# A change to a kernel

A Trainium2 kernel in raw Bass. Each change is traced through the code before it is run; then its result is given, and at the end why.

## The inputs

From the reference program:

~~~python
D_MODEL = 2048
BATCH = 1
SEQ = 512
DEPTH = 1
MIX_W = D_MODEL
POOL_W = MIX_W // 4
POOL_WINDOWS = (2, 4, 8, 16)
POOL_GROUP = POOL_W // len(POOL_WINDOWS)
GLA_W = MIX_W // 4
GLA_HEADS = 4
GLA_DV = GLA_W // GLA_HEADS
GLA_DK = GLA_DV // 2
GLA_RANK = 16
GLA_GATE_NORM = 16.0
GLA_CHUNK = 64
NSA_W = MIX_W // 2
NSA_HEAD_DIM = 64
NSA_HEADS = NSA_W // NSA_HEAD_DIM
NSA_GROUPS = 4
NSA_KV_W = NSA_GROUPS * NSA_HEAD_DIM
CMP_BLOCK = 32
CMP_STRIDE = 16
CMP_HIDDEN = 256
SLC_BLOCK = 64
N_SELECT = 16
WINDOW = 512
NSA_QBLOCK = 32
FORCE_BONUS = 100.0
FFN_HIDDEN = -(-8 * D_MODEL // (3 * 256)) * 256
EPS = 1e-6
IN_SIZES = (
    POOL_W,
    GLA_HEADS * GLA_DK,
    GLA_HEADS * GLA_DK,
    GLA_W,
    GLA_W,
    GLA_RANK,
    NSA_W,
    NSA_KV_W, NSA_KV_W,
    NSA_KV_W, NSA_KV_W,
    NSA_KV_W, NSA_KV_W,
    NSA_HEADS * 3,
)
IN_W = sum(IN_SIZES)
kernel_name = 'hybrid_pool_gla_nsa_block'
_drawn_inputs = setup_inputs
def setup_inputs(seed: int = 0) -> dict:
    key = jax.random.key(seed)
    ks = jax.random.split(key, 20)
    f32 = jnp.float32
    nrm = lambda k, shape, scale: jax.random.normal(k, shape, f32) * scale
    L, D = DEPTH, D_MODEL
    return {
        'x': nrm(ks[0], (BATCH, SEQ, D), 1.0),
        'c': nrm(ks[1], (BATCH, D), 1.0),
        'norm_mix_gain': 1.0 + nrm(ks[2], (L, D), 0.05),
        'norm_ffn_gain': 1.0 + nrm(ks[3], (L, D), 0.05),
        'w_mod': nrm(ks[4], (L, D, 6 * D), 0.5 * D ** -0.5),
        'b_mod': nrm(ks[5], (L, 6 * D), 0.02),
        'w_in': nrm(ks[6], (L, D, IN_W), D ** -0.5),
        'w_out': nrm(ks[7], (L, MIX_W, D), MIX_W ** -0.5),
        'pool_w': nrm(ks[8], (L, len(POOL_WINDOWS), POOL_GROUP, POOL_GROUP), POOL_GROUP ** -0.5),
        'pool_scale': 1.0 + nrm(ks[9], (L, POOL_W), 0.1),
        'gla_w_gk_up': nrm(ks[10], (L, GLA_RANK, GLA_HEADS * GLA_DK), GLA_RANK ** -0.5),
        'gla_b_gk': nrm(ks[11], (L, GLA_HEADS * GLA_DK), 0.02),
        'gla_norm_gain': 1.0 + nrm(ks[12], (L, GLA_DV), 0.05),
        'nsa_q_gain': 1.0 + nrm(ks[13], (L, NSA_HEAD_DIM), 0.05),
        'nsa_k_gain': 1.0 + nrm(ks[14], (L, 3, NSA_HEAD_DIM), 0.05),
        'nsa_cmp_pos': nrm(ks[15], (L, 2, CMP_BLOCK, NSA_HEAD_DIM), 0.02),
        'nsa_cmp_w1': nrm(ks[16], (L, 2, CMP_BLOCK * NSA_HEAD_DIM, CMP_HIDDEN), (CMP_BLOCK * NSA_HEAD_DIM) ** -0.5),
        'nsa_cmp_w2': nrm(ks[17], (L, 2, CMP_HIDDEN, NSA_HEAD_DIM), CMP_HIDDEN ** -0.5),
        'w_ffn_in': nrm(ks[18], (L, D, 2 * FFN_HIDDEN), D ** -0.5),
        'w_ffn_out': nrm(ks[19], (L, FFN_HIDDEN, D), FFN_HIDDEN ** -0.5),
    }
def setup_inputs(seed=0):
    import zlib
    import numpy as np
    out = dict(_drawn_inputs(seed))
    spreads = {}
    factors = {'norm_mix_gain': 4.135,
     'norm_ffn_gain': 3.877,
     'pool_scale': 4.072,
     'gla_w_gk_up': 3.573,
     'gla_b_gk': 38.889,
     'gla_norm_gain': 8.0,
     'nsa_q_gain': 8.0,
     'nsa_k_gain': 8.0,
     'nsa_cmp_pos': 34.26}
    for name, (base, spread) in spreads.items():
        noise = np.random.default_rng([zlib.crc32(name.encode()), seed]).standard_normal(out[name].shape)
        drawn = base * np.exp(spread * noise) if base else spread * noise
        out[name] = jnp.asarray(drawn.astype(out[name].dtype))
    for name, factor in factors.items():
        out[name] = (out[name] * factor).astype(out[name].dtype)
    return out
~~~

## The kernel

This version passes the check below. Parts that the changes do not touch are left out, as marked.

~~~python
from contextlib import ExitStack
import numpy as np
import concourse.bass as bass
from concourse import mybir
P = 128
D = 2048
S = 512
T = S // P
KD = D // P
U = 512
FFN = -(-8 * D // (3 * 256)) * 256
FG = FFN // (4 * P)
# ... lines 13 to 26 left out
SPLIT = 4
# ... lines 28 to 34 left out
class Chain:
# ... lines 36 to 43 left out
    def leave(self, count):
        assert self.n - self.start == self.per, (self.n - self.start, self.per)
        self.n, self.off = self.start + count * self.per, 0
def layer_kernel(nc, xt, wstream, mstream, vecs, rows, tabs, cmp_tab, up, pool_w, w1, w2, out):
    with ExitStack() as ctx:
# ... lines 49 to 51 left out
        def at(name, shape, dt=F32, offset=None):
            size = int(np.prod(shape[1:])) * 4
            if offset is None:
# ... lines 55 to 59 left out
        whi = at("whi", [P, SPLIT, U], F32R)
        wlo = at("wlo", [P, SPLIT, U], F32R)
        ident = at("ident", [P, P])
        ones = at("ones", [P, P])
        vec = at("vec", [P, V_END])
        cact = at("cact", [P, KD])
# ... lines 66 to 97 left out
        hmH = at("hmH", [P, KD, S], F32R, abase)
        hmL = at("hmL", [P, KD, S], F32R, abase + KD * S * 4)
        xT = at("xT", [P, KD, S], F32, pbase)
        xsq = at("xsq", [P, 2, S], F32, pbase + KD * S * 4)
        xvar = at("xvar", [P, S], F32, pbase + (KD + 2) * S * 4)
        xrstd = at("xrstd", [P, S], F32, pbase + (KD + 3) * S * 4)
# ... lines 104 to 165 left out
        ps = ctx.enter_context(nc.psum_tensor("ps", [P, 8, U], F32))
        raw_landed = [sem(f"raw_landed{i}") for i in range(4)]
        mod_landed = [sem(f"mod_landed{i}") for i in range(4)]
        pre_landed = [sem(f"pre_landed{i}") for i in range(8)]
        mod_scaled, mod_pool, kc_saved = (sem(n) for n in ("mod_scaled", "mod_pool", "kc_saved"))
        unit_hi, unit_ready, unit_used = sem("unit_hi"), sem("unit_ready"), sem("unit_used")
        dve_steps = sem("dve_steps")
        tile_done, proj_saved = sem("tile_done"), sem("proj_saved")
        x_landed, small_landed = [sem(f"x_landed{i}") for i in range(4)], sem("small_landed")
        act_own, dve_own = sem("act_own"), sem("dve_own")
        sq_ready, sq_summed, var_ready, std_ready = sem("sq_ready"), sem("sq_summed"), sem("var_ready"), sem("std_ready")
        xn_ready = sem("xn_ready")
        cact_ready = sem("cact_ready")
        mod_used, mod_summed, hm_ready = sem("mod_used"), sem("mod_summed"), sem("hm_ready")
        mod_pe, mod_read, hm_full, hm_hi = (sem(n) for n in ("mod_pe", "mod_read", "hm_full", "hm_hi"))
# ... lines 181 to 192 left out
        kc_hi, kc_lo, k_zeroed, rq_ready, pool_own = (sem(n) for n in (
            "kc_hi", "kc_lo", "k_zeroed", "rq_ready", "pool_own"))
        s_psum, s_saved, p_ready, pt_psum, pt_saved, pv_done = (sem(n) for n in (
            "s_psum", "s_saved", "p_ready", "pt_psum", "pt_saved", "pv_done"))
        cs_psum, cs_ready, cp_ready, cpt_psum, cpt_saved, cpv_done, o_read, o_saved = (sem(n) for n in (
            "cs_psum", "cs_ready", "cp_ready", "cpt_psum", "cpt_saved", "cpv_done", "o_read", "o_saved"))
        m_psum, m_hi, m_lo, mixed = sem("m_psum"), sem("m_hi"), sem("m_lo"), sem("mixed")
        x1_landed, x1_ready, x1_sq, x1_summed, u_ready, f_var, f_std, f_v, f_hi, f_ready = (sem(n) for n in (
            "x1_landed", "x1_ready", "x1_sq", "x1_summed", "u_ready", "f_var", "f_std", "f_v", "f_hi", "f_ready"))
        gate_done, gate_saved, up_saved, h_hi, h_lo, y_done, y_added = (sem(n) for n in (
            "gate_done", "gate_saved", "up_saved", "h_hi", "h_lo", "y_done", "y_added"))
        stored = sem("stored")
        block = ctx.enter_context(nc.Block())
        U_N, U_OUT, U_FFN = 28, UNITS_IN, UNITS_IN + UNITS_OUT
        def block_units(i):
            return 8 if i == 3 else KD
        def block_start(i):
# ... lines 210 to 219 stand in the diff
        NU = len(units)
        PREP_AT = (9, 13, 17, 21, 25, 29)
        s_users = []
        for n in range(NU):
            s_users.append(("unit", n))
            if (n - 3) // 32 + 1 < G and (n - 3) % 32 in PREP_AT and n >= 3:
                s_users.append(("prep", 6 * ((n - 3) // 32 + 1) + PREP_AT.index((n - 3) % 32)))
        s_place = {user: i for i, user in enumerate(s_users)}
        def s_bank(user):
            return s_place[user] % 3
        def prep_bank(g, step):
            return (4, 5, 6, 7, 2, 3)[step] if g == 0 else s_bank(("prep", 6 * g + step))
        POOL_ROWS = (3, 5, 2, 0, 3, 5, 4, 0, 3, 5, 4, 2, 4, 5, 3, 0)
        MOD_SUMS_IN = (95, 104, 114, 120)
        MOD_COUNT = (2, 4, 2, 0, 1, 4, 3, 0, 0, 2, 3, 2, 2, 3, 0, 0, 0, 0, 0, 0)
        MOD_WITH = [range(68 + sum(MOD_COUNT[:i]), 68 + sum(MOD_COUNT[:i + 1])) for i in range(20)]
        @block.sync
        def _(sp):
            def load_units(j, slot, wait=True):
                if wait:
                    sp.wait_ge(unit_ready, 2 * j - 6)
                sp.dma_start(raw[:, 2 * slot:2 * slot + 2, :].rearrange("p a b -> p (a b)"),
                             wstream[bass.ds(j * P, P), :]).then_inc(raw_landed[slot], 16)
            def load_mod(m, slot, wait=True, shared=None):
                if wait:
                    sp.wait_ge(mod_used, m - 3)
                    if shared is not None:
                        sp.wait_ge(shared, m - 3)
                sp.dma_start(modw[:, slot, :], mstream[bass.ds(m * P, P), :]).then_inc(mod_landed[slot], 16)
            sp.dma_start(vec[:, :], vecs).then_inc(small_landed, 16)
            sp.dma_start(ident[:, :], tabs[:, 0:P]).then_inc(small_landed, 16)
            sp.dma_start(ones[:, :], tabs[:, P:2 * P]).then_inc(small_landed, 16)
            for n in range(4):
                sp.dma_start(xT[:, 4 * n:4 * n + 4, :].rearrange("p a b -> p (a b)"),
                             xt[:, 4 * n * S:(4 * n + 4) * S]).then_inc(x_landed[n], 16)
            def load_pre(m):
                if m >= 8:
                    sp.wait_ge(mod_used, m - 7)
                    sp.wait_ge(mod_pe, m - 7)
                    sp.wait_ge(mod_pool, m - 7)
                sp.dma_start(pre_tile(m), mstream[m * P:(m + 1) * P, :]).then_inc(pre_landed[m % 8], 16)
            for m in range(8):
                load_pre(m)
            for m in range(8, 64):
                load_pre(m)
# ... lines 265 to 273 stand in the diff
            load_units(56, 0)
            load_units(57, 1)
            sp.wait_ge(c_hid, 2)
            for m in range(64, 68):
                load_mod(m, m % 4)
            for j in range(58, 78):
                load_units(j, j % 4)
                for m in MOD_WITH[j - 58]:
                    load_mod(m, m % 4)
            with sp.Fori(0, 6) as i:
                for s in range(4):
                    load_mod(4 * i + 96 + s, s)
            sp.wait_ge(mod_used, 120)
            for m in range(120, 124):
                load_mod(m, m % 4)
            with sp.Fori(0, 7) as i:
                for s in range(4):
                    load_units(4 * i + 78 + s, (s + 2) % 4)
                    load_mod(8 * i + 124 + 2 * s, 2 * s % 4)
                    load_mod(8 * i + 125 + 2 * s, (2 * s + 1) % 4)
            for j in range(106, 124):
                load_units(j, j % 4)
# ... lines 296 to 298 left out
            with sp.Fori(0, (UNITS // 2 - 124) // 4) as i:
                for s in range(4):
                    load_units(4 * i + 124 + s, s)
            for j in range(124 + (UNITS // 2 - 124) // 4 * 4, UNITS // 2):
                load_units(j, j % 4)
# ... lines 304 to 308 left out
        def _(pool):
            def low_parts(first, stop):
                with pool.Fori(first, stop) as i:
                    for r in range(8):
                        s = r % SPLIT
                        pool.wait_ge(unit_hi, 8 * i + r + 1)
                        nc.gpsimd.tensor_tensor(wlo[:, s, :], raw[:, r, :], whi[:, s, :].bitcast(F32),
                                                ALU.subtract).then_inc(unit_ready, 1)
            TT = nc.gpsimd.tensor_tensor
            def low_part(u):
                pool.wait_ge(unit_hi, u + 1)
                TT(wlo[:, u % SPLIT, :], raw[:, u % 8, :], whi[:, u % SPLIT, :].bitcast(F32),
                   ALU.subtract).then_inc(unit_ready, 1)
            def add_scaled(m):
                q, d = m // 8, m % 8
                if d == 0 and q >= 2:
                    pool.wait_ge(mod_summed, q - 1)
                pool.wait_ge(mod_scaled, m + 1)
                src = pre_tile(m)[:, P:U]
                if d == 0:
                    ins = nc.gpsimd.tensor_copy(pacc2[q % 2][:, :], src)
                else:
                    pool.wait_ge(mod_pool, m)
                    ins = TT(pacc2[q % 2][:, :], pacc2[q % 2][:, :], src, ALU.add)
                ins.then_inc(mod_pool, 1)
            for m in range(64):
# ... lines 335 to 341 stand in the diff
                low_part(u)
            def gains(g):
                if g:
                    pool.wait_ge(n_tr, 6 * g)
                q_gain = row[:, R_QG:R_QG + DH].unsqueeze(1).to_broadcast([P, T * R, DH])
                for a in range(2):
                    TT(qn[:, :, :, a, :].rearrange("p t r d -> p (t r) d"),
                       q_tok[:, g, :, :].rearrange("p t (r d) -> p (t r) d", d=DH), q_gain, ALU.mult)
                for b in range(2):
                    k_gain = row[:, R_KG + (1 + b) * DH:R_KG + (2 + b) * DH].unsqueeze(1).to_broadcast([P, T, DH])
                    for a in range(2):
                        ins = TT(kn[:, :, (2 * b + a) * DH:(2 * b + a + 1) * DH],
                                 kv_tok[b][:, :, g * DH:(g + 1) * DH], k_gain, ALU.mult)
                ins.then_inc(n_qk, 1)
            own = Chain(pool, pool_own)
            def mod_row(n):
# ... lines 358 to 361 left out
                scal = cact[:, 2 * d + e:2 * d + e + 1].to_broadcast([P, U])
                acc = pmod[q - 12][:, :]
                if d == 0 and e == 0:
                    own(TT(acc, src, scal, ALU.mult))
                    return
                own(TT(src, src, scal, ALU.mult))
                ins = TT(acc, acc, src, ALU.add)
# ... lines 369 to 383 left out
            pool.wait_ge(mod_read, 13)
# ... lines 385 to 403 left out
        def _(pe):
            def passes(acc, xa, xb, wa, wb, x_stationary, first, last):
                for n, (xo, wo) in enumerate(((xa, wa), (xb, wa), (xa, wb))):
                    lhs, rhs = (xo, wo) if x_stationary else (wo, xo)
                    ins = nc.tensor.matmul(acc, lhs, rhs, start=first and n == 0, stop=last and n == 2)
                return ins
            def token_block(u0, xH, xL, nk, bank, free, after, shifted):
                for k in range(nk):
                    s = k % SPLIT
                    pe.wait_ge(unit_ready, u0 + (k + 1))
                    for t in range(T):
# ... lines 415 to 418 left out
                        tok = slice(t * P, (t + 1) * P)
                        ins = passes(ps[:, bank + t, :], xH[:, k, tok], xL[:, k, tok], whi[:, s, :], wlo[:, s, :],
                                     True, k == 0, k == nk - 1)
                        if t == T - 1:
                            ins.then_inc(unit_used, 1)
                        elif k == nk - 1:
                            ins.then_inc(tile_done, 1)
                    after(k)
            def value_block(u0, after):
                for j in range(8):
                    s = j % SPLIT
                    pe.wait_ge(unit_ready, u0 + (j + 1))
                    for kk in range(2):
                        k = 2 * j + kk
                        for c in range(2):
                            if k == 0:
                                pe.wait_ge(proj_saved, 12 + c + 1)
                            col = slice((2 * kk + c) * P, (2 * kk + c + 1) * P)
                            ins = passes(ps[:, c, :], hmH[:, k, :], hmL[:, k, :], whi[:, s, col], wlo[:, s, col],
                                         False, k == 0, k == KD - 1)
                            if k == KD - 1 and c == 0:
                                ins.then_inc(tile_done, 1)
# ... lines 441 to 494 stand in the diff
                                     stop=j < 1, skip_group_check=True)
                pe.wait_ge(mod_pool, 8 * q + 8)
                for j in range(3):
                    ins = nc.tensor.matmul(acc[:, 1 + j:2 + j], pacc2[q % 2][:, j * P:(j + 1) * P], ones[:, 0:1],
                                           start=False, stop=True, skip_group_check=True)
                ins.then_inc(mod_summed, 1)
            def sum_squares(k):
# ... lines 502 to 518 stand in the diff
                for j in range(4):
                    ins = nc.tensor.matmul(ps[:, bank, j:j + 1], macc[:, j * P:(j + 1) * P], ones[:, 0:1],
                                           start=True, stop=True)
                ins.then_inc(mod_summed, 1)
            def sum_pool_columns(bank):
                pe.wait_ge(mod_used, 120)
                for i in range(3):
                    for j in range(4):
                        ins = nc.tensor.matmul(ps[:, bank, 4 * i + j:4 * i + j + 1], pmod[i][:, j * P:(j + 1) * P],
                                               ones[:, 0:1], start=True, stop=True)
                ins.then_inc(mod_summed, 3)
            def gate_inputs():
                pe.wait_ge(gla_const, 16 * 5)
                pe.wait_ge(act_gla, 1)
                pe.wait_ge(proj_saved, 4)
                pe.wait_ge(kc_saved, 2)
                pe.wait_ge(xs_shift, 2)
                pe.wait_ge(mod_read, 9)
# ... lines 537 to 544 left out
            def level_part(l, n):
# ... lines 546 to 554 left out
                for c in range(4):
                    tok = slice((2 * (n // 2) + c // 2) * P, (2 * (n // 2) + c // 2 + 1) * P)
# ... lines 557 to 593 left out
            def pool_windows(g):
# ... lines 595 to 597 left out
                u_g = slice(g * P, (g + 1) * P)
# ... lines 599 to 624 left out
            def beside(n):
                if n == 0:
                    gate_inputs()
                elif n < 5:
                    level_part(0, n - 1)
                elif 10 <= n < 38:
                    level_part(1 + (n - 10) // 4, (n - 10) % 4)
                elif n == 39:
                    decayed_keys()
                elif 40 <= n < 44:
                    linear_attention(n - 40)
                elif 48 <= n < 52:
                    pool_windows(n - 48)
                elif 52 <= n < 56:
                    pool_mix(n - 52)
                elif 66 <= n < 74:
                    compress(0, 2 * (n - 66))
                elif n == 75:
                    pe.wait_ge(c_hsaved, 1)
                    pe.wait_ge(w2_landed, 16)
                    for m in range(2):
                        ins = nc.tensor.matmul(ps[:, 6, 0:DH], hid[:, m, :], w2s[:, 0, m, :], start=m == 0, stop=m == 1)
                    ins.then_inc(c_out, 1)
                elif n == 78:
                    pe.wait_ge(c_dve, 1)
                    nc.tensor.transpose(ps[:, 7, 0:P], kcn[:, :, :].rearrange("p a b -> p (a b)"),
                                        ident[:, :]).then_inc(c_out, 1)
                elif 79 <= n < 87:
                    compress(1, 2 * (n - 79))
                elif 88 <= n < 92:
                    g = n - 88
                    pe.wait_ge(c_act, g + 1)
                    pe.wait_ge(c_dve, 2)
                    for m in range(2):
                        ins = nc.tensor.matmul(ps[:, 6 + g % 2, 0:DH], hrep[:, m, :], w2s[:, 1, m, :],
                                               start=m == 0, stop=m == 1)
                    ins.then_inc(c_out, 1)
                elif n in MOD_SUMS_IN:
                    if n == MOD_SUMS_IN[0]:
                        pe.wait_ge(c_saved, 1)
                    sum_columns(8 + MOD_SUMS_IN.index(n), 7)
            for i in range(8):
                if i == 3:
                    value_block(block_start(3), lambda k: beside(KD * 3 + k))
                else:
                    token_block(block_start(i), hmH, hmL, KD, 0, lambda t: (proj_saved, 20 if i == 4 and t else 4 * i + t + 1),
                                after=lambda k: beside(KD * i + k), shifted=i == 4)
# ... lines 672 to 675 left out
            def prep(g, step):
                bank = prep_bank(g, step)
                if step == 0:
                    pe.wait_ge(n_qk, g + 1)
                if g == 0 and step >= 4:
                    pe.wait_ge(proj_saved, 36)
                if g:
                    s_free(("prep", 6 * g + step))
                for i in range(4):
                    if step < 2:
                        src = kn[:, i, step * P:(step + 1) * P]
                    else:
                        src = qn[:, step - 2, i, :, :].rearrange("p a d -> p (a d)")
# ... lines 689 to 705 left out
            def cmp_scores(tile):
# ... lines 707 to 711 left out
                key = slice(g * NCMP, (g + 1) * NCMP)
# ... lines 713 to 745 left out
            for step in range(6):
                prep(0, step)
# ... lines 748 to 776 left out
            def weight_unit(u, s, bank, kq, xH, xL, nk, ready=None):
                pe.wait_ge(unit_ready, u + 1)
                for kk in range(4):
                    k = 4 * kq + kk
                    if ready is not None:
                        pe.wait_ge(*ready(k))
                    col = slice(kk * P, (kk + 1) * P)
                    ins = passes(ps[:, bank, :], xH[:, k, :], xL[:, k, :], whi[:, s, col], wlo[:, s, col],
                                 False, k == 0, k == nk - 1)
                ins.then_inc(unit_used, 1)
            def norm_sum(c):
                pe.wait_ge(x1_sq, c + 1)
                nc.tensor.matmul(ps[:, 7, :], ones[:, :], x1sq[:, c % 2, :], start=c == 0,
                                 stop=c == KD - 1).then_inc(x1_summed, 1)
            for c in range(KD):
                if c >= 4:
                    pe.wait_ge(x1_ready, c - 3)
                for kq in range(4):
                    weight_unit(U_OUT + 4 * c + kq, kq, c % 4, kq, mixH, mixL, KD,
# ... lines 796 to 806 left out
            for kq in range(4):
                for p in range(3):
                    for b in range(2):
                        n = 6 * kq + 2 * p + b
                        weight_unit(U_FFN + n, n % 4, 2 * p + b, kq, hfH, hfL, KD, hf_ready)
                        if n in (4, 20):
                            sum_columns({4: 22, 20: 23}[n], 6)
            pe.wait_ge(mod_read, 25)
            for b in range(2):
                for kq in range(4):
                    weight_unit(U_FFN + 24 + 4 * b + kq, kq, 6 + b, kq, hfH, hfL, KD)
            def gate_tile(u, n, p):
                pe.wait_ge(gate_saved, n - 1)
                for kq in range(4):
                    weight_unit(u + kq, kq, 2 * (p % 2), kq, hfH, hfL, KD)
            def up_tile(u, n, p):
                pe.wait_ge(up_saved, n - 1)
                for kq in range(4):
                    weight_unit(u + kq, kq, 2 * (p % 2) + 1, kq, hfH, hfL, KD)
# ... lines 826 to 830 left out
            with pe.Fori(0, FG - 1) as j:
                base = U_FFN + 32 + UNITS_FFN * j
                gate_tile(base, 4 * j + 4, 0)
                down_tiles(base + 4, j)
                pe.wait_ge(up_saved, 4 * j + 3)
                nc.tensor.matmul(ps[:, 1, 0:P], ident[:, :], ones[:, :], start=True, stop=True)
                up_tile(base + 20, 4 * j + 4, 0)
                for p in range(1, 4):
                    gate_tile(base + 24 + 8 * (p - 1), 4 * j + (4 + p), p)
                    up_tile(base + 28 + 8 * (p - 1), 4 * j + (4 + p), p)
            down_tiles(UNITS - 16, FG - 1)
        @block.scalar
        def _(act):
            A = nc.scalar.activation
            def split(rounds, first, stop):
                for k in range(first, stop):
                    if k % 2 == 0:
                        act.wait_ge(raw_landed[k % 8 // 2], 16 * rounds + 16 * (k // 8 + 1))
                    act.wait_ge(unit_used, 8 * rounds + (k + 1))
# ... lines 850 to 863 stand in the diff
                A(part, part, ACT.Copy, scale=cact[:, 2 * (m % 8):2 * (m % 8) + 1]).then_inc(mod_scaled, 1)
            def hm_high(k):
                act.wait_ge(hm_full, k + 1)
# ... lines 867 to 875 stand in the diff
                hm_high(k)
            for dst, src in ((ptab[:, :, :].rearrange("p a b -> p (a b)"), tabs[:, 2 * P:14 * P]),
                             (gmask[:, :, :].rearrange("p a b -> p (a b)"), tabs[:, 14 * P:22 * P]),
# ... lines 879 to 885 stand in the diff
                else:
                    act.wait_ge(unit_used, used(25))
                A(qkT[:, c, :], ps[:, c, :], ACT.Copy, scale=DH ** -0.5 if c < 2 else 1.0).then_inc(proj_saved, 1)
            split(0, 29, 30)
            act.wait_ge(unit_used, used(26))
            A(lgT[0:64, :], ps[0:64, 4, :], ACT.Copy).then_inc(act_gla, 1)
            split(0, 30, 31)
            for c in range(2):
                if c == 0:
                    act.wait_ge(tile_done, 4)
                else:
                    act.wait_ge(unit_used, used(28))
                for a in range(2):
                    ins = A(xs[0:64, 0, 2 * c + a, 0:S], ps[a * 64:(a + 1) * 64, 5 + c, :], ACT.Copy)
                ins.then_inc(kc_saved, 1)
            split(0, 31, 32)
            def high(u):
                if u % 2 == 0:
                    act.wait_ge(raw_landed[u % 8 // 2], 16 * (u // 8 + 1))
                act.wait_ge(unit_used, u + 1)
                A(whi[:, u % SPLIT, :], raw[:, u % 8, :], ACT.Copy).then_inc(unit_hi, 1)
            def save_tile(i, t):
                if t < (1 if i == 3 else 3):
                    act.wait_ge(tile_done, tiles_before(i) + t + 1)
                else:
                    act.wait_ge(unit_used, used(block_start(i + 1)))
# ... lines 912 to 932 left out
            def beside(n):
# ... lines 934 to 936 left out
                elif n == 1:
# ... lines 938 to 941 left out
                elif n in (7, 8, 11, 15, 19, 23, 27):
# ... lines 943 to 945 left out
                elif n == 31:
# ... lines 947 to 950 left out
                elif n == 39:
# ... lines 952 to 955 left out
                elif 40 <= n < 44:
# ... lines 957 to 963 left out
                elif n == 46:
                    act.wait_ge(var_ready, 2)
                    A(rstd[:, :], ss[:, :], ACT.Sqrt).then_inc(std_ready, 1)
                elif 48 <= n < 52:
# ... lines 968 to 972 left out
                elif 52 <= n < 56:
# ... lines 974 to 979 left out
                elif n == 74:
                    compress_hidden(0)
                    act.dma_start(w1s[:, :, :].rearrange("p a b -> p (a b)"), w1[1]).then_inc(w1_landed, 16)
                elif n == 76:
                    act.wait_ge(var_ready, 3)
                    A(rstd[:, 0:1], ss[:, 0:1], ACT.Sqrt).then_inc(std_ready, 1)
                elif n == 79:
                    act.wait_ge(c_out, 2)
                    A(kcT[:, :], ps[:, 7, 0:P], ACT.Copy).then_inc(c_dve, 1)
                elif n == 87:
# ... lines 990 to 992 left out
                elif 88 <= n < 92:
# ... lines 994 to 1003 left out
                elif n == 102:
                    act.wait_ge(qk_var, 1)
                    A(rk[:, :, :], rk[:, :, :], ACT.Sqrt).then_inc(qk_std, 1)
                elif n == 121:
                    act.wait_ge(qk_var, 2)
                    A(rq[:, 0, :], rq[:, 0, :], ACT.Sqrt).then_inc(qk_std, 1)
            for i in range(8):
                last = block_units(i) - 1
                for k in range(last + 1):
# ... lines 1013 to 1019 left out
                    if i == 3:
                        beside(KD * i + 2 * k)
                        beside(KD * i + 2 * k + 1)
                    else:
                        beside(KD * i + k)
# ... lines 1025 to 1027 left out
            def first_high(step):
                act.wait_ge(n_tr, step + 1)
                dst = kA[0][:, step, :] if step < 2 else qs[0][:, step - 2, :]
                A(dst, ps[:, prep_bank(0, step), :], ACT.Copy).then_inc(n_hi, 1)
# ... lines 1032 to 1045 left out
            for step in range(6):
                first_high(step)
            A(kcA[:, :], kcT[:, :], ACT.Copy).then_inc(kc_hi, 1)
            exps(0)
            for n in range(NU + 3):
# ... lines 1051 to 1061 left out
                if n == 16:
                    act.wait_ge(qk_var, 3)
                    A(rq[:, 1, :], rq[:, 1, :], ACT.Sqrt).then_inc(qk_std, 1)
# ... lines 1065 to 1081 left out
            for c in range(KD):
                split((U_OUT + 4) // 8, 4 * c, 4 * c + 1)
                if c:
                    square(c - 1)
                split((U_OUT + 4) // 8, 4 * c + 1, 4 * c + 4)
            square(KD - 1)
            act.wait_ge(f_var, 1)
            A(ps[:, 7, :], fvar[:, :], ACT.Sqrt).then_inc(f_std, 1)
# ... lines 1090 to 1103 left out
            for n in range(6):
                split(FIRST, n, n + 1)
                hf_high(4 + 2 * n)
                hf_high(5 + 2 * n)
            split(FIRST, 6, 19)
            A(gsil[:, 0, :], ps[:, 0, :], ACT.Silu).then_inc(gate_saved, 1)
            split(FIRST, 19, 21)
            A(gsil[:, 1, :], ps[:, 2, :], ACT.Silu).then_inc(gate_saved, 1)
            h_high(0, 0)
            split(FIRST, 21, 23)
# ... lines 1114 to 1116 left out
            split(FIRST, 23, 25)
            h_high(2, 2)
            split(FIRST, 25, 28)
            act.wait_ge(up_saved, 2)
            A(gsil[:, 1, :], ps[:, 6, :], ACT.Silu).then_inc(gate_saved, 1)
            split(FIRST, 28, 32)
            h_high(3, 3)
            with act.Fori(0, FG - 1) as j:
                rounds = 6 * j + (U_FFN + 36) // 8
                split(rounds, 0, 4)
                gate_act(4 * j + 4, 0)
                split(rounds, 4, 24)
                h_high(4 * j + 4, 0)
                for p in range(1, 4):
                    split(rounds, 24 + 8 * (p - 1), 28 + 8 * (p - 1))
                    gate_act(4 * j + (4 + p), p)
                    split(rounds, 28 + 8 * (p - 1), 32 + 8 * (p - 1))
                    h_high(4 * j + (4 + p), p)
            split(UNITS // 8 - 1, 0, 12)
        @block.vector
        def _(dve):
            own = Chain(dve, dve_own)
            V = nc.vector
            V.memset(rstd[:, :], 0.0).then_inc(unit_used, SPLIT)
            V.memset(macc[:, :], 0.0).then_inc(mod_read, 1)
            dve.wait_ge(mod_read, 1)
            def mod_step(q, d, e):
                src, scal = modw[:, d % 4, e * U:(e + 1) * U], cact[:, 2 * d + e:2 * d + e + 1]
# ... lines 1145 to 1155 left out
                    dve.wait_ge(mod_used, 8 * q + (d + 1))
            def add_mod(q):
                for d in range(8):
                    mod_step(q, d, 0)
                    mod_step(q, d, 1)
            def pre_mod(q, inside=None):
                acc = pacc[q % 2]
                if q >= 2:
                    dve.wait_ge(mod_summed, q - 1)
                for d in range(8):
                    m = 8 * q + d
                    dve.wait_ge(pre_landed[m % 8], 16 * (m // 8 + 1))
                    src, scal = pre_tile(m)[:, U:2 * U], cact[:, 2 * d + 1:2 * d + 2]
                    if d == 0:
                        ins = V.tensor_scalar(acc[:, :], src, scal, None, ALU.mult)
                    else:
                        ins = V.scalar_tensor_tensor(out=acc[:, :], in0=src, scalar=scal, in1=acc[:, :],
# ... lines 1173 to 1179 stand in the diff
                V.tensor_tensor(modc[:, 4 * q:4 * q + 4], ps[:, 7, 4 * (q % 2):4 * (q % 2) + 4],
                                vec[:, V_B + 4 * q:V_B + 4 * q + 4], ALU.add).then_inc(mod_read, 1)
                dve.wait_ge(mod_read, q + 2)
            def modulate_rows(kq):
                own(V.scalar_tensor_tensor(out=acol[:, 4 * kq:4 * kq + 4], in0=modc[:, 8 * kq + 4:8 * kq + 8], scalar=1.0,
                                           in1=vec[:, V_GMIX + 4 * kq:V_GMIX + 4 * kq + 4], op0=ALU.add, op1=ALU.mult))
                dve.wait_ge(xn_ready, 4 * kq + 4)
                for k in range(4 * kq, 4 * kq + 6):
                    if k < 4 * kq + 4:
                        V.tensor_scalar(xT[:, k, :], xT[:, k, :], acol[:, k:k + 1], modc[:, 8 * kq + k % 4:8 * kq + k % 4 + 1],
                                        ALU.mult, ALU.add).then_inc(hm_full, 1)
                    if k >= 4 * kq + 2:
                        dve.wait_ge(hm_hi, k - 1)
                        V.tensor_tensor(hmL[:, k - 2, :], xT[:, k - 2, :], hmH[:, k - 2, :].bitcast(F32),
                                        ALU.subtract).then_inc(hm_ready, 1)
            def normalise_rows(kq):
                dve.wait_ge(std_ready, 1)
                for k in range(4 * kq, 4 * kq + 4):
                    V.tensor_tensor(xT[:, k, :], xT[:, k, :], xrstd[:, :], ALU.mult).then_inc(xn_ready, 1)
# ... lines 1199 to 1201 left out
            own(V.tensor_scalar(xvar[:, :], ps[:, 0, :], 1.0 / D, EPS, ALU.mult, ALU.add))
            V.reciprocal(xvar[:, :], xvar[:, :]).then_inc(var_ready, 1)
            pre_mod(1, lambda: pre_columns(0))
            normalise_rows(0)
            for kq in range(1, 4):
                def last_rows():
                    pre_columns(2 * kq - 1)
                    modulate_rows(kq - 1)
                pre_mod(2 * kq, last_rows)
                normalise_rows(kq)
                pre_mod(2 * kq + 1, lambda: pre_columns(2 * kq))
# ... lines 1213 to 1219 left out
            def finish_mod(q, bank):
                dve.wait_ge(mod_summed, q + 1)
                V.tensor_tensor(modc[:, bass.ds(32 + 4 * (q - 8), 4)], ps[:, bank, 0:4],
                                vec[:, bass.ds(V_B + 32 + 4 * (q - 8), 4)], ALU.add).then_inc(mod_read, 1)
                dve.wait_ge(mod_read, q + 2)
# ... lines 1225 to 1244 left out
            for step in (1, 2, 4, 8, 16, 32, 64):
                a = bb[cur][:, :, :].rearrange("p f (t s) -> p (f t) s", t=T)
                b = bb[1 - cur][:, :, :].rearrange("p f (t s) -> p (f t) s", t=T)
                V.tensor_tensor(b[:, :, step:P], a[:, :, step:P], a[:, :, 0:P - step], ALU.add)
                own(V.tensor_copy(b[:, :, 0:step], a[:, :, 0:step]))
# ... lines 1250 to 1322 left out
            V.tensor_scalar(ss[:, :], ss[:, :], 1.0 / P, EPS, ALU.mult, ALU.add).then_inc(var_ready, 1)
            dve.wait_ge(std_ready, 2)
# ... lines 1325 to 1342 left out
            for v in range(2):
# ... lines 1344 to 1349 left out
                if v == 0:
# ... lines 1351 to 1354 left out
                    V.tensor_scalar(ss[:, 0:1], ss[:, 0:1], 1.0 / DH, EPS, ALU.mult, ALU.add).then_inc(var_ready, 1)
                    dve.wait_ge(std_ready, 3)
# ... lines 1357 to 1407 left out
            def first_low(step):
                bank = prep_bank(0, step)
                dve.wait_ge(n_hi, step + 1)
                if step < 2:
                    V.tensor_tensor(kB[0][0:64, step, :], ps[0:64, bank, :],
                                    kA[0][0:64, step, :].bitcast(F32), ALU.subtract).then_inc(n_lo, 1)
                else:
                    low = qs[0][64:128, step - 2, :]
                    V.tensor_tensor(low, ps[64:128, bank, :], low.bitcast(F32), ALU.subtract).then_inc(n_lo, 1)
            def prep_parts(g, step):
                bank = prep_bank(g, step)
                dve.wait_ge(n_tr, 6 * g + step + 1)
                if step == 0 and g >= 2:
                    dve.wait_ge(s_psum, 32 * (g - 1))
                    dve.wait_ge(cs_psum, T * (g - 1))
                high = kA[g % 2][:, step, :] if step < 2 else qs[g % 2][:, step - 2, :]
                own(V.tensor_copy(high, ps[:, bank, :]))
                if step < 2:
                    V.tensor_tensor(kB[g % 2][0:64, step, :], ps[0:64, bank, :],
                                    kA[g % 2][0:64, step, :].bitcast(F32), ALU.subtract).then_inc(n_lo, 1)
                else:
                    low = qs[g % 2][64:128, step - 2, :]
# ... lines 1430 to 1470 left out
            for step in range(6):
                first_low(step)
# ... lines 1473 to 1515 left out
            def finish_pool_mod(bank):
                dve.wait_ge(mod_summed, 15)
                V.tensor_tensor(modc[:, 48:60], ps[:, bank, 0:12], vec[:, V_B + 48:V_B + 60], ALU.add).then_inc(mod_read, 3)
                dve.wait_ge(mod_read, 16)
            dve.wait_ge(x1_landed, 16 * 4)
            for c in range(KD):
                dve.wait_ge(unit_used, used(U_OUT + 4 * (c + 1)))
# ... lines 1523 to 1564 left out
            for p in range(4):
                dve.wait_ge(unit_used, used(U_FFN + (20 + 2 * p if p < 3 else 32)))
                hidden(p, p, 2 * p + 1)
                hidden_low(p, p)
            def add_down(g, used_at):
                for d in range(KD):
                    dve.wait_ge(unit_used, used_at + (d + 1))
# ... lines 1572 to 1575 left out
            with dve.Fori(0, FG - 1) as j:
                base = used(U_FFN + 32) + UNITS_FFN * j
                add_down(j, base + 4)
                for p in range(4):
                    dve.wait_ge(unit_used, base + (24 + 8 * p))
# ... lines 1581 to 1583 left out
def shape_tables():
# ... lines 1585 to 1587 left out
    for w in POOL_WINDOWS:
        inside = (s_ <= t_) & (s_ > t_ - w)
        own = (s_ == t_).astype(np.float32)
        bands += [inside / np.minimum(t_ + 1, w) - own, inside / w - own, (s_ - P > t_ - w) / w]
    masks = [s_ == t_]
    for h in LEVELS:
        masks.append((s_ // (2 * h) == t_ // (2 * h)) & (s_ % (2 * h) < h) & (t_ % (2 * h) >= h))
    away = s_ + (S - P) - np.arange(S)[None, :]
    away = np.where(away >= 0, away, FAR)
    tabs = np.concatenate([np.eye(P), np.ones((P, P))] + bands + masks + [away], axis=1).astype(np.float32)
# ... lines 1598 to 1604 left out
def lay_out(a):
# ... lines 1606 to 1613 left out
    for kq in range(4):
        units[7 * kq:7 * kq + 4] = qk[4 * kq:4 * kq + 4]
        for k in range(4):
            units[7 * kq + 4, :, k * 64:(k + 1) * 64] = narrow[4 * kq + k]
        units[7 * kq + 5:7 * kq + 7] = pairs(kc[4 * kq:4 * kq + 4])
    n = 28
    for c in (0, 1024, 1536, None, 3600, 4112, 2064, 2576):
        part = pairs(vc) if c is None else k_tiles(w_in[:, c:c + U])
# ... lines 1622 to 1631 left out
    parts += [tile[kq:kq + 1] for kq in range(4) for p in range(3) for tile in (gate[p], up[p])]
# ... lines 1633 to 1637 left out
    parts.append(down(FG - 1))
# ... lines 1639 to 1662 left out
def kernel(**inputs):
    import concourse.bacc as bacc
    from concourse.bass_utils import run_bass_kernel_spmd
    arrays = {n: np.ascontiguousarray(v) for n, v in lay_out({k: np.asarray(v) for k, v in inputs.items()}).items()}
    nc = bacc.Bacc("TRN2", target_bir_lowering=False, num_devices=1)
    args = {n: nc.dram_tensor("in_" + n, v.shape, mybir.dt.from_np(v.dtype), kind="ExternalInput").ap()
            for n, v in arrays.items()}
    y = nc.dram_tensor("out_y", (D, S), F32, kind="ExternalOutput").ap()
    layer_kernel(nc, out=y, **args)
    r = run_bass_kernel_spmd(nc, [{"in_" + n: v for n, v in arrays.items()}], core_ids=[0])
    return r.results[0]["out_y"].T.reshape(1, S, D)
~~~

## The check

Each version is built for the chip and then run in the instruction-level simulator with its race detector on. The run must end, and the outputs must be finite and agree with the reference within bounds. A version can fail by a data race, a semaphore race, a deadlock, NaN or inf, wrong values, a read of memory that it has not written, or a refusal by the build. The simulator fills memory that was never written with NaN and refuses most reads of bytes that still belong to an earlier tile. The race detector takes semaphore waits and drains, with what follows from them, as order. Queue order serves between TensorE's matmuls and transposes, except in the row-tile case below; on another engine it does not order a compute instruction's write after an earlier compute instruction's read, whatever the distance. It also counts as data races, when nothing orders them, two engines on one PSUM bank and 32-partition quadrant, reads included; two matmuls from different row tiles of one tiling mode into one bank and quadrant; and two Pool instructions in which different Q7 cores both read or both write the same 16 partitions, the cores being counted from each operand's start partition. A wait on an engine's compute instruction covers its earlier compute instructions. Most reads of SBUF or PSUM bytes last written under another tensor's name are refused, padding included.

## Change 1, to the kernel above

~~~diff
--- before.py
+++ after.py
@@ -210,10 +210,17 @@
             return U_N + KD * i - (8 if i > 3 else 0)
         def tiles_before(i):
             return 4 + 3 * i - (2 if i > 3 else 0)
-        STEP_UNIT = {16 * (u // 7 + 1) + (4, 6, 8, 11, 13, 15, 17)[u % 7]: u for u in range(20)}
-        STEP_SPLIT = {step + 2: u + 4 for step, u in STEP_UNIT.items() if step + 2 < 64}
-        STEP_SPLIT.update({10 + u: u for u in range(4)})
-        UNIT_LOADS = (8, 10, 14, 18, 22, 26, 35, 40, 44, 49, 53, 57, 60)
+        def piece_step(u, p):
+            return 16 * (u // 7 + 1) + 5 + (4 * (u % 7) + p) * 16 // 28
+        STEP_PIECES = {}
+        for u in range(21):
+            for p in range(4):
+                STEP_PIECES.setdefault(piece_step(u, p), []).append((u, p))
+        LATE_PIECES = [(u, p) for u in range(28) for p in range(4) if u >= 21 or piece_step(u, p) >= 64]
+        SPLIT_STEP = [10 + u for u in range(4)] + [piece_step(u, 3) + 3 for u in range(24)]
+        STEP_SPLIT = {step: u for u, step in enumerate(SPLIT_STEP) if step < 64}
+        FIRST_SPLITS = len(STEP_SPLIT)
+        UNIT_LOADS = [SPLIT_STEP[2 * j] + 2 for j in range(14) if SPLIT_STEP[2 * j] + 2 < 64]
         def pre_tile(m):
             return modw[:, m % 8, :] if m % 8 < 4 else modx[:, m % 8 - 4, :]
         units = [(g, t, r, b) for g in range(G) for t in range(T) for r in range(R) for b in range(2)]
@@ -265,9 +272,8 @@
                 if m in UNIT_LOADS:
                     j = UNIT_LOADS.index(m)
                     load_units(j, j % 4, wait=j >= 4)
-            load_units(13, 1)
-            load_units(14, 2)
-            load_units(15, 3)
+            for j in range(len(UNIT_LOADS), 16):
+                load_units(j, j % 4)
             with sp.Fori(0, 10) as i:
                 for s in range(4):
                     load_units(4 * i + 16 + s, s)
@@ -335,7 +341,7 @@
                 add_scaled(m)
                 if m in STEP_SPLIT:
                     low_part(STEP_SPLIT[m])
-            for u in range(23, 32):
+            for u in range(FIRST_SPLITS, 32):
                 low_part(u)
             low_parts(4, U_OUT // 8)
             for u in range(U_OUT // 8 * 8, U_OUT):
@@ -441,54 +447,36 @@
                     ins.then_inc(unit_used, 1)
                     after(2 * j)
                     after(2 * j + 1)
-            def first_unit(u):
+            def first_piece(u, p):
                 kq, i, s = u // 7, u % 7, u % SPLIT
-                pe.wait_ge(unit_ready, u + 1)
-                if u == 0:
+                if p == 0:
+                    pe.wait_ge(unit_ready, u + 1)
+                if u == 0 and p == 0:
                     pe.wait_ge(var_ready, 1)
                 if i < 4:
-                    k = 4 * kq + i
-                    pe.wait_ge(hm_ready, k + 1)
-                    for c in range(4):
-                        col = slice(c * P, (c + 1) * P)
-                        ins = passes(ps[:, c, :], hmH[:, k, :], hmL[:, k, :], whi[:, s, col], wlo[:, s, col],
-                                     False, k == 0, k == KD - 1)
-                        if k == KD - 1 and c < 3:
-                            ins.then_inc(tile_done, 1)
+                    k, col, acc = 4 * kq + i, slice(p * P, (p + 1) * P), ps[:, p, :]
+                    signals = k == KD - 1 and p < 3
                 elif i == 4:
-                    for k in range(4 * kq, 4 * kq + 4):
-                        col = slice((k % 4) * 64, (k % 4) * 64 + 64)
-                        ins = passes(ps[0:64, 4, :], hmH[:, k, :], hmL[:, k, :], whi[:, s, col], wlo[:, s, col],
-                                     False, k == 0, k == KD - 1)
+                    k, col, acc = 4 * kq + p, slice(p * 64, p * 64 + 64), ps[0:64, 4, :]
+                    signals = False
                 else:
-                    for kk in range(2):
-                        k = 4 * kq + 2 * (i - 5) + kk
-                        for c in range(2):
-                            col = slice((2 * kk + c) * P, (2 * kk + c + 1) * P)
-                            ins = passes(ps[:, 5 + c, :], hmH[:, k, :], hmL[:, k, :], whi[:, s, col], wlo[:, s, col],
-                                         False, k == 0, k == KD - 1)
-                            if k == KD - 1 and c == 0:
-                                ins.then_inc(tile_done, 1)
-                ins.then_inc(unit_used, 1)
-            def keep_busy(count):
-                for n in range(count):
-                    nc.tensor.matmul(ps[64:128, 4, 0:P], ones[:, 0:64], ones[:, :], start=True, stop=True,
-                                     skip_group_check=True)
-            def modulate(q, beside=None):
-                acc = ps[:, 7, 4 * (q % 2):4 * (q % 2) + 4]
-                if q:
-                    pe.wait_ge(mod_read, q + 1)
-                for d in range(8):
-                    m = 8 * q + d
-                    pe.wait_ge(pre_landed[m % 8], 16 * (m // 8 + 1))
-                    nc.tensor.matmul(acc[:, 0:1], pre_tile(m)[:, 0:P], cact[:, 2 * d:2 * d + 1], start=d == 0, stop=False,
-                                     skip_group_check=True).then_inc(mod_pe, 1)
-                    if beside is not None:
-                        beside(d)
-                    elif m in STEP_UNIT:
-                        first_unit(STEP_UNIT[m])
-                    else:
-                        keep_busy(6 if m < 16 else 3)
+                    k, col, acc = 4 * kq + 2 * (i - 5) + p // 2, slice(p * P, (p + 1) * P), ps[:, 5 + p % 2, :]
+                    signals = k == KD - 1 and p % 2 == 0
+                pe.wait_ge(hm_ready, k + 1)
+                ins = passes(acc, hmH[:, k, :], hmL[:, k, :], whi[:, s, col], wlo[:, s, col], False, k == 0, k == KD - 1)
+                if signals:
+                    ins.then_inc(tile_done, 1)
+                if p == 3:
+                    ins.then_inc(unit_used, 1)
+            def quarter_sums(q):
+                return ps[:, 7, 4 * (q % 2):4 * (q % 2) + 4]
+            def mod_column(m):
+                q, d = m // 8, m % 8
+                pe.wait_ge(pre_landed[m % 8], 16 * (m // 8 + 1))
+                nc.tensor.matmul(quarter_sums(q)[:, 0:1], pre_tile(m)[:, 0:P], cact[:, 2 * d:2 * d + 1], start=d == 0,
+                                 stop=False, skip_group_check=True).then_inc(mod_pe, 1)
+            def sum_quarter(q):
+                acc = quarter_sums(q)
                 pe.wait_ge(mod_used, 8 * q + 8)
                 for j in range(4):
                     nc.tensor.matmul(acc[:, j:j + 1], pacc[q % 2][:, j * P:(j + 1) * P], ones[:, 0:1], start=False,
@@ -502,17 +490,27 @@
                 pe.wait_ge(sq_ready, k + 1)
                 nc.tensor.matmul(ps[:, 0, :], ones[:, :], xsq[:, k % 2, :], start=k == 0,
                                  stop=k == KD - 1).then_inc(sq_summed, 1)
-            def square_pair(d):
-                sum_squares(2 * d)
-                sum_squares(2 * d + 1)
             pe.wait_ge(small_landed, 48)
             pe.wait_ge(cact_ready, 1)
-            modulate(0, square_pair)
-            modulate(1)
-            for q in range(2, 8):
-                modulate(q)
-            for u in range(20, 28):
-                first_unit(u)
+            for m in range(64):
+                q, d = m // 8, m % 8
+                if q and d == 3:
+                    pe.wait_ge(mod_read, q + 1)
+                    for n in range(m - 3, m + 1):
+                        mod_column(n)
+                elif q == 0 or d > 3:
+                    mod_column(m)
+                if q == 0:
+                    sum_squares(2 * d)
+                    sum_squares(2 * d + 1)
+                for u, p in STEP_PIECES.get(m, ()):
+                    first_piece(u, p)
+                if q and d == 1:
+                    sum_quarter(q - 1)
+            for n, (u, p) in enumerate(LATE_PIECES):
+                if n == 4:
+                    sum_quarter(7)
+                first_piece(u, p)
             def sum_columns(q, bank):
                 pe.wait_ge(mod_used, 8 * q + 8)
                 pe.wait_ge(mod_read, q + 1)
@@ -850,14 +848,12 @@
                     A(whi[:, k % SPLIT, :], raw[:, k % 8, :], ACT.Copy).then_inc(unit_hi, 1)
             act.wait_ge(small_landed, 48)
             A(cact[:, :], vec[:, V_C:V_C + KD], ACT.Silu).then_inc(cact_ready, 1)
-            for k in range(KD):
+            def square_x(k):
                 if k % 4 == 0:
                     act.wait_ge(x_landed[k // 4], 16)
                 if k >= 2:
                     act.wait_ge(sq_summed, k - 1)
                 A(xsq[:, k % 2, :], xT[:, k, :], ACT.Square).then_inc(sq_ready, 1)
-            act.wait_ge(var_ready, 1)
-            A(xrstd[:, :], xvar[:, :], ACT.Sqrt).then_inc(std_ready, 1)
             def scale_rows(m):
                 act.wait_ge(pre_landed[m % 8], 16 * (m // 8 + 1))
                 part = pre_tile(m)[:, P:U]
@@ -867,9 +863,16 @@
                 A(hmH[:, k, :], xT[:, k, :], ACT.Copy).then_inc(hm_hi, 1)
             act.wait_ge(cact_ready, 1)
             for m in range(64):
+                if m < 8:
+                    square_x(2 * m)
+                    square_x(2 * m + 1)
                 scale_rows(m)
-                if m >= 16 and 2 <= m % 16 < 6:
-                    hm_high(4 * (m // 16 - 1) + m % 16 - 2)
+                if m == 11:
+                    act.wait_ge(var_ready, 1)
+                    A(xrstd[:, :], xvar[:, :], ACT.Sqrt).then_inc(std_ready, 1)
+                if m >= 16 and m % 16 in (3, 4):
+                    hm_high(4 * (m // 16 - 1) + 2 * (m % 16) - 6)
+                    hm_high(4 * (m // 16 - 1) + 2 * (m % 16) - 5)
                 if m in STEP_SPLIT:
                     split(0, STEP_SPLIT[m], STEP_SPLIT[m] + 1)
             for k in range(12, 16):
@@ -879,7 +882,7 @@
                              (row[:, :], rows.partition_broadcast(P)),
                              (poolw[:, :], pool_w), (upw[0:16, :], up)):
                 act.dma_start(dst, src).then_inc(gla_const, 16)
-            split(0, 23, 29)
+            split(0, FIRST_SPLITS, 29)
             for c in range(4):
                 if c < 3:
                     act.wait_ge(tile_done, c + 1)
@@ -1173,7 +1176,7 @@
                                                      op0=ALU.mult, op1=ALU.add)
                     ins.then_inc(mod_used, 1)
                     dve.wait_ge(mod_used, m + 1)
-                    if d == 1 and inside is not None:
+                    if d == 2 and inside is not None:
                         inside()
             def pre_columns(q):
                 dve.wait_ge(mod_summed, q + 1)
~~~

### Trace

Step 1. Hunks in order.
- Plan: `STEP_UNIT` becomes `STEP_PIECES` and `LATE_PIECES`. `SPLIT_STEP`, `STEP_SPLIT`, `FIRST_SPLITS` and `UNIT_LOADS` are recomputed.
- Sync: the tail loads become `range(len(UNIT_LOADS), 16)`, touching `raw`, `raw_landed`, `unit_ready`.
- Pool: the tail starts at `FIRST_SPLITS`, touching `wlo`.
- PE: units are cut into four pieces in banks 0 to 6. `keep_busy` (bank 4, upper half) goes. `modulate` becomes `mod_column` and `sum_quarter` in bank 7.
- PE main loop: columns 8q..8q+3 are held until d == 3, and `sum_quarter(q-1)` runs at d == 1.
- ACT: squares are interleaved, the square root sits at m == 11, `hm_high` goes in pairs at m%16 = 3 and 4, and the tail is `split(0, FIRST_SPLITS, 29)`.
- DVE: `inside()` runs after d == 2.

Step 2. The plan in numbers. `(4*i+3)*16//28` for i = 0..6 gives 1, 4, 6, 8, 10, 13, 15. Last pieces of kq 0 fall at steps 22, 25, 27, 29, 31, 34, 36, and later kq add 16. `SPLIT_STEP` is therefore 10, 11, 12, 13, 25, 28, 30, 32, 34, 37, 39, 41, 44, 46, 48, 50, 53, 55, 57, 60, 62, 64, and so on. Keys below 64 are distinct and cover units 0..20, so `FIRST_SPLITS` = 21. `UNIT_LOADS` is 12, 14, 27, 32, 36, 41, 46, 50, 55, 59, ten entries. Step 64 for j = 10 is excluded. Sync then loads j = 10..15, and `Fori` begins at 16: every unit is loaded once. ACT splits 21..28 and then the existing 29, 30, 31. Pool takes 21..31.

Step 3. Raw slots. Load j ≥ 4 waits `unit_ready` 2j-6, the count that covers unit 2j-7, the last occupant of the slot. Load 10 waits for 14. Odd splits lean on the even split's `raw_landed` wait earlier on ACT. This is covered.

Step 4. Do the pieces rebuild each unit's sums? For i < 4, piece p writes bank p with k = 4kq+i and columns pP. For i == 4, k = 4kq+p, 64 columns, `ps[0:64, 4, :]`. For i = 5, 6, k = 4kq+2(i-5)+p//2, bank 5+p%2, and the old column `(2*kk+c)*P` equals pP. `k == 0` occurs once per bank, so each start clears a bank that holds no other open sum. Bank 7 is separate.

Step 5. Signals. Unit 24 (k = 15) gives `tile_done` at p = 0, 1, 2. Unit 27 gives the fourth at p = 2. `unit_used` comes at p = 3 only. Unit 25 gives none. That matches ACT's `tile_done` 1..4, `used(25)`, `used(26)` and `used(28)`. A wait on the fourth piece covers the first three, because the Trainium skill's TensorE page says matmuls complete in program order.

Step 6. Does the bank 7 start spoil a quarter? For q = 1: step 8 has no column, step 9 runs `sum_quarter(0)`, and step 11 waits `mod_read` 2 before column 8 starts. Column 8 clears bits across the bank, but quarter 0 is already summed and read by `pre_columns(0)`. The PSUM page says such a clear leaves data alone; the mod_read wait also separates DVE's read from PE's writes. Columns 1..3 then find clear bits and overwrite, column 0 accumulates. For q = 7: sum 6 at 57, columns 56..59 at step 59, 60..63 singly, sum 7 late. Every column is issued once.

Step 7. Does the hold of columns stall the loads? `load_pre(m)` needs `mod_pe` m-7, hence column m-8, issued at PE step m-5 at the latest. PE step 11 needs DVE to have passed m = 10, whose load needs `mod_pe` 3. PE step 19 needs `mod_read` 3: DVE passes m = 18 (load needs column 10), then `mod_summed` 2 from PE step 17. At q = 7, step 59 needs DVE m = 58, whose load needs column 50, issued at step 51. The order always descends.

Step 8. Start of the run. ACT m = 0 squares rows 0 and 1, and PE step 0 sums them; `square_x(2)` waits `sq_summed` 1. All sixteen end by PE step 7. The producer of `var_ready` is printed after left-out lines 1199 to 1201 and before `pre_mod(1, ...)`, so ACT's wait at 11 asks nothing of DVE beyond m = 7. ACT's split of unit 0 at 10 needs sync's step 12, i.e. `mod_used`, `mod_pe`, `mod_pool` at 5, all attainable. `normalise_rows(0)` follows m = 15 and needs ACT 11. The `xsq` reuse is held by `sq_summed`, and bank 0 passes to unit 0 through `pe.wait_ge(var_ready, 1)`.

Step 9. Modulated rows. DVE enters `modulate_rows(0)` after m = 18 and needs ACT's `hm_high(0..3)`, now at 19 and 20; 2·3-6 = 0 and 2·4-6 = 2, giving 0, 1, 2, 3. DVE writes two rows before it first waits for `hm_hi`, so ACT's `hm_full` 1 and 2 are met. ACT steps 19 and 20 need loads with `mod_used` 12 and 13. Pieces start at 21. For kq 1, DVE stops at 34 and ACT answers at 35, 36; on the way ACT 34 splits unit 8, needing unit 4 used (PE 31) and sync 36, i.e. `mod_used` 29. No demand exceeds DVE 34. For kq 2, DVE stops at 50, ACT answers at 51 and 52, and unit 15 at ACT 50 needs unit 11 used at PE 47. Pieces begin at 53. Each `first_piece` also waits for its own `hm_ready` k+1.

Step 10. Units against pieces. Unit 4: split ACT 25, unit 0 used at PE 22, load at sync 27 needing column 19 (PE 19) and `mod_used` 20; first piece at 30. Unit 6: ACT 30, sync 32 needing column 24, held until PE 27; first piece 34. Unit 10: ACT 39, sync 41, column 33 at PE 35; first piece 43. Unit 20: ACT 62 needs unit 16, used at PE 59, and load 10 after sync 63, which needs `mod_pe` 56. There is no cycle.

Step 11. The tail. Late pieces begin where 4i+p ≥ 20, i.e. units 19 and 20 whole. The first four are unit 19, split at ACT 60 and loaded at sync 59, before `sum_quarter(7)`. That sum needs `mod_pool` 64; Pool passes `low_part(20)` at 62, which needs ACT 62, free by step 10. Unit 21 onward needs ACT past `hm_high(12..15)`, hence the final rows, hence quarter 7: already summed. Had unit 21 stood before the sum it would have locked; `if n == 4` keeps it after. The left-out DVE lines 1213 to 1219 presumably hold that last modulation; their text cannot be checked.

Step 12. Buffer reuse. `pacc[q%2]` is rewritten after `mod_summed` q-1, and `pacc2` likewise in `add_scaled`. `wlo` and `whi` slots follow `unit_used` k+1, Pool through `unit_hi`. Pre tiles need the DVE, PE and Pool counts before reload. ACT's scaling touches P:U, PE's column read 0:P, DVE's U:2U. ACT's constant DMAs still follow `hm_high(15)`, reached only after quarter 7. The removed `keep_busy` wrote the upper half of bank 4, while the printed reader takes `ps[0:64, 4, :]`, and no wait goes with it.

Step 13. Weighing. No operand kind is new, and no fault was found. The riskiest access is the bank 7 start of a new quarter beside DVE's read of the former one, closed by `pe.wait_ge(mod_read, q + 1)` before the held columns. The next is the late order around `sum_quarter(7)`, closed by `if n == 4`. The forecast is that the version passes.

Verdict before the run: it passes the check (chance of passing: 88 in 100).

### Result

The version passed the check. It also gave the right result on a Trainium2 chip.

## Why change 1 passed

A near version failed with a data race:

~~~text
PsumBankConflict: PSUM bank conflict (core 0): DVE READ(ps) and the earlier PE WRITE(ps) both use PSUM bank 7, partitions 0-31, and nothing orders them: the earlier instruction is PE instruction #39 and engine DVE is only synchronized with PE instructions through #31.
Prior Instruction I-1722 :  PE Matmult wait:S[pre_landed7]>=32 out=[dt.float32@ps_set+3588:[[4096, 128], [1, 1]]] in=[dt.float32@cact_55_set+14:[[16, 128], [1, 1]], dt.float32@modx_87_set+3072:[[4096, 128], [1, 128]]] start_tensor_calc=False stop_tensor_calc=False tile_size=(128, 128) tile_position=(0, 0)  update:S[mod_pe]++1
[cut]
~~~

From that version to this one:

~~~diff
--- before.py
+++ after.py
@@ -495,11 +495,9 @@
             for m in range(64):
                 q, d = m // 8, m % 8
-                if q and d == 2:
-                    sum_quarter(q - 1)
-                    if q >= 2:
-                        pe.wait_ge(mod_read, q)
-                    for n in range(m - 2, m + 1):
+                if q and d == 3:
+                    pe.wait_ge(mod_read, q + 1)
+                    for n in range(m - 3, m + 1):
                         mod_column(n)
-                elif q == 0 or d > 2:
+                elif q == 0 or d > 3:
                     mod_column(m)
                 if q == 0:
@@ -508,4 +506,6 @@
                 for u, p in STEP_PIECES.get(m, ()):
                     first_piece(u, p)
+                if q and d == 1:
+                    sum_quarter(q - 1)
             for n, (u, p) in enumerate(LATE_PIECES):
                 if n == 4:
@@ -871,7 +871,7 @@
                     act.wait_ge(var_ready, 1)
                     A(xrstd[:, :], xvar[:, :], ACT.Sqrt).then_inc(std_ready, 1)
-                if m >= 16 and m % 16 in (4, 5):
-                    hm_high(4 * (m // 16 - 1) + 2 * (m % 16) - 8)
-                    hm_high(4 * (m // 16 - 1) + 2 * (m % 16) - 7)
+                if m >= 16 and m % 16 in (3, 4):
+                    hm_high(4 * (m // 16 - 1) + 2 * (m % 16) - 6)
+                    hm_high(4 * (m // 16 - 1) + 2 * (m % 16) - 5)
                 if m in STEP_SPLIT:
                     split(0, STEP_SPLIT[m], STEP_SPLIT[m] + 1)
@@ -1177,5 +1177,5 @@
                     ins.then_inc(mod_used, 1)
                     dve.wait_ge(mod_used, m + 1)
-                    if d == 3 and inside is not None:
+                    if d == 2 and inside is not None:
                         inside()
             def pre_columns(q):
~~~

The weak point is PSUM bank 7, which two quarters share: `quarter_sums(q)` alternates between column offsets 0 and 4, while DVE reads the finished quarter there. The ordering line is `pe.wait_ge(mod_read, q + 1)`, placed before the held columns 8q to 8q+3. DVE's read in `pre_columns(q-1)` increments `mod_read` to q+1, counting the memset's 1. `sum_quarter(q - 1)` runs at d == 1, so between that sum and the wait PE writes only banks 0 to 6.

The near version summed at d == 2, waited only `mod_read` q, and that only for q >= 2, and issued columns at once. Its message shows this. The PE write waits `pre_landed7` >= 32, which fits m = 15; offset 3588 is 7·512 + 4, quarter 1's first column. The DVE read is likely that of `pre_columns(0)`, on other columns of the same bank. DVE was synchronized only through PE #31, while the write is #39. The rule, in the PSUM page and in the message, is that bank and quadrant count, not the address. The wait cannot lock: DVE reaches its read after m = 8q+2, whose load needs `mod_pe` 8q-5, met earlier.

The trace in hindsight. The forecast was right. Step 6 decided it: the q+1 wait stands between DVE's read and the next columns. Step 9 is false in "DVE writes two rows before it first waits for `hm_hi`": with k = 4·kq+2 the row is written before `dve.wait_ge(hm_hi, k - 1)`, so three rows precede it; the conclusion stands. Step 8 rested on left-out lines 1199 to 1201 for `var_ready` asking nothing of DVE beyond m = 7, and step 11 on lines 1213 to 1219 for the last modulation ("presumably"). The pass settles both as free of deadlock.

To carry over. When a change moves PE writes into a PSUM bank whose other columns another engine still reads, check that PE waits for an increment that covers that very read, not only the previous quarter's.
